# A change to a kernel

A Trainium2 kernel in Tile for eight cores. Each change is traced through the code before it is run; then its result is given, and at the end why.

## The inputs

From the reference program:

~~~python
D_MODEL = 1024
BATCH = 1
SEQ = 1024
DEPTH = 1
ATT_HEADS = 8
ATT_QK_DIM = 64
ATT_V_DIM = 2 * ATT_QK_DIM
ATT_QK_WIDTH = ATT_HEADS * 2 * ATT_QK_DIM
ATT_WIDTH = ATT_HEADS * ATT_V_DIM
Q_BLOCK = 128
REL_BUCKETS = 32
REL_MAX_DIST = 128
SSM_INNER = 2 * D_MODEL
SSM_HEAD_DIM = 64
SSM_HEADS = SSM_INNER // SSM_HEAD_DIM
SSM_GROUPS = 8
SSM_HEADS_PER_GROUP = SSM_HEADS // SSM_GROUPS
SSM_STATE = 128
SSM_CONV = 4
SSM_CHUNK = 256
SSM_CONV_DIM = SSM_INNER + 2 * SSM_GROUPS * SSM_STATE
N_BRANCH = 2
EPS = 1e-6
SPLITS = (ATT_QK_WIDTH, ATT_QK_WIDTH, ATT_WIDTH, ATT_WIDTH,
          SSM_INNER, SSM_CONV_DIM, SSM_HEADS, N_BRANCH * D_MODEL)
D_IN_PROJ = sum(SPLITS)
SPLIT_IDX = [int(v) for v in np.cumsum(SPLITS)[:-1]]
kernel_name = "hybrid_diffattn_mamba2_gated_parallel"
~~~

The reference program's inputs, by name, type and shape, before any split over the cores:

~~~text
x: bfloat16 [1, 1024, 1024]
g_pre: bfloat16 [1, 1024]
w_in: bfloat16 [1, 1024, 12320]
att_lambda_q1: bfloat16 [1, 64]
att_lambda_k1: bfloat16 [1, 64]
att_lambda_q2: bfloat16 [1, 64]
att_lambda_k2: bfloat16 [1, 64]
att_subln_g: bfloat16 [1, 128]
rel_bias: bfloat16 [32, 8]
conv_w: bfloat16 [1, 4, 4096]
conv_b: bfloat16 [1, 4096]
dt_bias: bfloat16 [1, 32]
a_log: bfloat16 [1, 32]
d_skip: bfloat16 [1, 32]
ssm_norm_g: bfloat16 [1, 2048]
w_att_proj: bfloat16 [1, 1024, 1024]
w_ssm_proj: bfloat16 [1, 2048, 1024]
w_out: bfloat16 [1, 1024, 1024]
g_post: bfloat16 [1, 1024]
~~~

## The kernel

This version passes the check below.

~~~python
import math
import ml_dtypes
import numpy as np
import concourse.bass as bass
from concourse import mybir
from concourse.libnrt import PhysicalAddress, logical_to_physical_core_id
from concourse.replica_groups import get_dma_mask_from_physical
BF = mybir.dt.bfloat16
F32 = mybir.dt.float32
AF = mybir.ActivationFunctionType
OP = mybir.AluOpType
AX = mybir.AxisListType
GROUPS = [list(range(8))]
EPS = 1e-6
NEG = -1e30
P = 128
LAMBDA_INIT = 0.8 - 0.6 * math.exp(-0.3 * 0)
OFF_Q, OFF_K, OFF_V, OFF_G = 0, 1024, 2048, 3072
OFF_Z, OFF_XS, OFF_B, OFF_C = 4096, 6144, 8192, 9216
OFF_DT, OFF_M = 10240, 10272
def input_shard_spec():
    return {}
def _bucket(n):
    nf = np.maximum(n, 1).astype(np.float32)
    large = 16 + (np.log(nf / np.float32(16)) / np.float32(math.log(8.0)) * np.float32(16)).astype(np.int32)
    large = np.minimum(large, 31)
    return np.where(n < 16, n, large)
def _constants():
    i = np.arange(P)
    ident = np.eye(P)
    flip = np.eye(P)[::-1]
    cbm = np.where(i[None, :] >= i[:, None], 0.25, 0.0)
    neg = np.where(i[None, :] >= i[:, None], 0.0, NEG)
    ones = np.ones((P, P))
    sel = np.zeros((P, 32))
    for r in range(96):
        sel[r, r % 32] = 1.0
    packed = np.concatenate([ident, flip, cbm, neg, ones, sel], axis=1)
    tri = np.where(i[None, :] >= i[:, None], 1.0, 0.0)
    packed32 = np.concatenate([tri, np.ones((P, P))], axis=1)
    m = np.arange(384)
    dist = 255 - m
    oh = np.zeros((33, 384))
    ok = dist >= 0
    b = _bucket(np.maximum(dist, 0))
    oh[b[ok], m[ok]] = 1.0
    oh[31, ok] -= 1.0
    oh[32, ~ok] = NEG
    return (
        packed.astype(np.float32).astype(ml_dtypes.bfloat16),
        packed32.astype(np.float32),
        oh.astype(np.float32).astype(ml_dtypes.bfloat16),
    )
def _routes(arm):
    me = arm.logical % 8
    base = arm.logical - me
    res = []
    for r in range(8):
        phys = logical_to_physical_core_id(base + r, arm.node_id_4)
        res.append((PhysicalAddress.from_phys(phys), get_dma_mask_from_physical(int(arm) % 128, phys)))
    return me, res
def _gather0(tc, every, mine, stream=None):
    with tc.collective(replica_groups=GROUPS, shared_outs=[every], sems=7, stream=stream) as cc:
        for arm in tc.SwitchCoreId([mybir.EngineType.Pool], n=128):
            me, routes = _routes(arm)
            if me:
                pa, mask = routes[0]
                cc.remote_dma_fused([bass.RemoteDMATransfer(
                    dma_engine_mask=mask,
                    src=mine,
                    dst=bass.Dst(every[:, me, :], rid=pa.rid, pnc=pa.pnc, write_sem=cc.sems[me - 1].sem),
                )])
            else:
                cc.wait_entry_barrier(synchronizes=[every])
                for r in range(1, 8):
                    cc.wait_inc(cc.sems[r - 1], bin(routes[r][1]).count("1"), acquire=[every[:, r, :]])
def kernel(tc, ins, outs):
    nc = tc.nc
    ins = {k: v[:] for k, v in ins.items()}
    pid = nc.partition_id()
    V, S, G, T = nc.vector, nc.scalar, nc.gpsimd, nc.tensor
    cbf_np, cf_np, oh_np = _constants()
    cbf_d = nc.inline_tensor(cbf_np, name="cbf")
    cf_d = nc.inline_tensor(cf_np, name="cf")
    oh_d = nc.inline_tensor(oh_np, name="oh")
    gvec_d = nc.dram_tensor("gvec", [1, 384], BF)
    x = ins["x"][0]
    w_in = ins["w_in"][0]
    out = outs[0][0]
    with (
        tc.sbuf_pool(name="cst", bufs=1) as cst,
        tc.sbuf_pool(name="wk", bufs=2) as wk,
        tc.psum_pool(name="ps", bufs=2) as ps,
        tc.psum_pool(name="ps1", bufs=1) as ps1,
        tc.psum_pool(name="ps4", bufs=4) as ps4,
    ):
        def mm(name="mm"):
            return ps.tile([P, 512], F32, name=name, tag="mm")
        def sm(shape, dt=F32, name="sm"):
            return ps1.tile(shape, dt, name=name, tag="sm")
        def tp(shape, dt=BF, name="tp"):
            return ps1.tile(shape, dt, name=name, tag="tp")
        with tc.block(schedule_with_timeline_sim=True):
            order = tc.manual_schedule(engines={mybir.EngineType.SP, mybir.EngineType.Pool})
            order.__enter__()
            SP, POOL = mybir.EngineType.SP, mybir.EngineType.Pool
            wr = w_in.rearrange("(k p) n -> p k n", p=P)
            def wslice(off, width):
                return wr[:, :, off:off + 8 * width][:, :, bass.ds(pid * width, width)]
            def crow(ap, off, width):
                return ap[:, off:off + 8 * width][:, bass.ds(pid * width, width)]
            x_sb = cst.tile([P, 8, 1024], BF, name="x_sb", tag="x16")
            gpr = cst.tile([8, P], BF, name="gpr")
            cbf = cst.tile([P, 672], BF, name="cbf")
            ident, flip = cbf[:, 0:128], cbf[:, 128:256]
            cbmask, negm = cbf[:, 256:384], cbf[:, 384:512]
            ones_bf, sel = cbf[:, 512:640], cbf[0:96, 640:672]
            cf = cst.tile([P, 256], F32, name="cf")
            tri, ones_f = cf[:, 0:128], cf[:, 128:256]
            w_big = cst.tile([P, 8, 1284], BF, name="w_big", tag="w20")
            w_q, w_k, w_vgd = w_big[:, :, 0:128], w_big[:, :, 128:256], w_big[:, :, 256:516]
            w_xbc, w_z = w_big[:, :, 516:1028], w_big[:, :, 1028:1284]
            rows = cst.tile([32, P], BF, name="rows")
            relc = cst.tile([33, 1], BF, name="relc")
            oh = cst.tile([33, 384], BF, name="oh")
            mhalf = cst.tile([P, 8], F32, name="mhalf")
            qz = cst.tile([P, 2, 1024], BF, name="qz", tag="qz4")
            lamv = cst.tile([P, 4, 64], BF, name="lamv")
            brow = cst.tile([P, 12], BF, name="brow")
            cbrow = cst.tile([P, 512], BF, name="cbrow")
            uT = cst.tile([P, 4, 1027], BF, name="uT", tag="u8")
            gsb = cst.tile([1, 384], BF, name="gsb")
            hank = cst.tile([P, 256], BF, name="hank")
            w_m = [cst.tile([P, 8, 1024], BF, name=f"w_m{j}", tag="x16" if j == 0 else "w_m1") for j in range(2)]
            w_ssm = cst.tile([P, 16, 1024], BF, name="w_ssm")
            x_own = cst.tile([64, 2, 1024], BF, name="x_own")
            xr = x.rearrange("(i p) d -> p i d", p=P)
            cw, cb_in = ins["conv_w"][0], ins["conv_b"]
            V.memset(relc[:], 1.0)
            V.memset(rows[:], 0.0)
            V.memset(qz[64:128, 0, :], 0.0)
            V.memset(qz[0:64, 1, :], 0.0)
            V.memset(cbrow[:], 0.0)
            V.memset(uT[:, :, 0:3], 0.0)
            for j in range(2):
                nc.scalar.dma_start(out=x_sb[:, j, :], in_=xr[:, j, :])
            G.memset(mhalf[:], -0.5)
            nc.gpsimd.dma_start(out=relc[0:32, :], in_=ins["rel_bias"][:, bass.ds(pid, 1)])
            nc.gpsimd.dma_start(out=rows[8:12, :], in_=crow(cw, 2048, 128))
            nc.gpsimd.dma_start(out=rows[12:16, :], in_=crow(cw, 3072, 128))
            for blk in range(2):
                nc.gpsimd.dma_start(out=rows[4 * blk:4 * blk + 4, :], in_=crow(cw, 0, 256)[:, blk * P:(blk + 1) * P])
            nc.sync.dma_start(out=ident, in_=cbf_d[:, 0:128])
            nc.sync.dma_start(out=oh[:], in_=oh_d[:])
            for j in range(2, 4):
                nc.sync.dma_start(out=x_sb[:, j, :], in_=xr[:, j, :])
            nc.sync.dma_start(out=gpr[:], in_=ins["g_pre"].rearrange("a (b c) -> (a b) c", c=P))
            nc.sync.dma_start(out=w_q, in_=wslice(OFF_Q, 128))
            nc.sync.dma_start(out=w_k, in_=wslice(OFF_K, 128))
            bank = ps1.tile([P, 512], F32, name="bank", tag="sm")
            warm = bank[:, 0:128]
            for j in range(44):
                T.matmul(warm, ident, ident, start=j == 0, stop=j == 43)
            gp_ps = tp([P, 8])
            T.transpose(gp_ps[:], gpr[:], ident[0:8, 0:8])
            gpre = cst.tile([P, 8], F32, name="gpre")
            V.tensor_copy(gpre[:], gp_ps[:])
            gps = bank[0:1, 0:384]
            T.matmul(gps, relc[:], oh[:], start=True, stop=True)
            S.copy(gsb[:], gps)
            for j in range(2):
                nc.sync.dma_start(out=x_sb[:, 4 + 2 * j:6 + 2 * j, :], in_=xr[:, 4 + 2 * j:6 + 2 * j, :])
            nc.sync.dma_start(out=gvec_d[:], in_=gsb[:])
            nc.sync.dma_start(out=w_vgd[:, :, 0:128], in_=wslice(OFF_V, 128))
            nc.sync.dma_start(out=w_vgd[:, :, 128:256], in_=wslice(OFF_G, 128))
            base = gvec_d[:]
            han_ap = bass.AP(base.tensor, base.offset, [[1, P], [1, 256]])
            nc.sync.dma_start(out=hank[:], in_=han_ap)
            nc.sync.dma_start(out=cbf[:, 128:672], in_=cbf_d[:, 128:672])
            for j, nm in enumerate(("dt_bias", "a_log", "d_skip")):
                nc.sync.dma_start(out=brow[:, 4 * j:4 * j + 4], in_=ins[nm][:, bass.ds(pid * 4, 4)].to_broadcast([P, 4]))
            nc.sync.dma_start(out=w_vgd[:, :, 256:260], in_=wslice(OFF_DT, 4))
            nc.sync.dma_start(out=w_xbc[:, :, 384:512], in_=wslice(OFF_C, 128))
            nc.sync.dma_start(out=w_xbc[:, :, 256:384], in_=wslice(OFF_B, 128))
            nc.sync.dma_start(out=w_xbc[:, :, 0:256], in_=wslice(OFF_XS, 256))
            nc.sync.dma_start(out=cbrow[0:1, 0:256], in_=crow(cb_in, 0, 256))
            nc.sync.dma_start(out=cbrow[0:1, 256:384], in_=crow(cb_in, 2048, 128))
            nc.sync.dma_start(out=cbrow[0:1, 384:512], in_=crow(cb_in, 3072, 128))
            nc.sync.dma_start(out=cf[:], in_=cf_d[:])
            nc.sync.dma_start(out=w_z, in_=wslice(OFF_Z, 256))
            for g in range(2):
                nc.sync.dma_start(out=x_own[:, g, :], in_=x[512 * g:512 * g + 512, :][bass.ds(pid * 64, 64), :])
            for j in range(2):
                nc.sync.dma_start(out=w_m[j][:], in_=wr[:, :, OFF_M + 1024 * j:OFF_M + 1024 * j + 1024])
            for j in range(2):
                nc.sync.dma_start(out=w_ssm[:, 8 * j:8 * j + 8], in_=ins["w_ssm_proj"][0].rearrange("(k p) n -> p k n", p=P)[:, 8 * j:8 * j + 8])
            xss = cst.tile([P, 8], F32, name="xss")
            xrs = cst.tile([P, 8], F32, name="xrs")
            hT = cst.tile([P, 8, 1024], BF, name="hT", tag="h16")
            kT = cst.tile([P, 1024], BF, name="kT")
            v_sb = cst.tile([P, 8, P], BF, name="v_sb")
            gs = cst.tile([P, 8, P], BF, name="gs")
            dtr = cst.tile([P, 8, 4], F32, name="dtr")
            def norm_half(h):
                tiles = [ps4.tile([P, 2, 512], BF, name="tx", tag="S") for _ in range(4)]
                for pair in range(2):
                    i0 = 4 * h + 2 * pair
                    junk = wk.tile([P, 1024], BF, name="junk", tag="p0")
                    S.activation(junk[:], x_sb[:, i0, :], AF.Square, accum_out=xss[:, i0:i0 + 1])
                    junk2 = wk.tile([P, 1024], BF, name="junk2", tag="am")
                    if h:
                        S.activation(junk2[:], x_sb[:, i0 + 1, :], AF.Square, accum_out=xss[:, i0 + 1:i0 + 2])
                    else:
                        V.tensor_tensor_reduce(junk2[:], x_sb[:, i0 + 1, :], x_sb[:, i0 + 1, :], 1.0, 0.0, OP.mult, OP.add, xss[:, i0 + 1:i0 + 2])
                    V.tensor_scalar(xrs[:, i0:i0 + 2], xss[:, i0:i0 + 2], 1.0 / 1024, EPS, OP.mult, OP.add)
                    G.tensor_tensor(xrs[:, i0:i0 + 2], xrs[:, i0:i0 + 2], mhalf[:, 0:2], OP.pow)
                    for i in (i0, i0 + 1):
                        xn = wk.tile([P, 1024], BF, name="xn", tag="p1")
                        V.tensor_scalar(xn[:], x_sb[:, i, :], xrs[:, i:i + 1], None, OP.mult)
                        c = (i % 4) * P
                        for k in range(8):
                            T.transpose(tiles[k // 2][:, k % 2, c:c + P], xn[:, k * P:(k + 1) * P], ident)
                for k in range(8):
                    dst = hT[:, k, h * 512:h * 512 + 512]
                    if k % 3 == 1:
                        S.activation(dst, tiles[k // 2][:, k % 2, :], AF.Copy, scale=gpre[:, k:k + 1])
                    else:
                        V.tensor_scalar(dst, tiles[k // 2][:, k % 2, :], gpre[:, k:k + 1], None, OP.mult)
            def qk_half(h):
                sl = slice(h * 512, h * 512 + 512)
                pq = mm()
                for k in range(8):
                    T.matmul(pq[:], w_q[:, k, :], hT[:, k, sl], start=k == 0, stop=k == 7)
                V.tensor_scalar(qz[0:64, 0, sl], pq[0:64, :], 0.125, None, OP.mult)
                S.mul(qz[64:128, 1, sl], pq[64:128, :], 0.125)
                pk = mm()
                for k in range(8):
                    T.matmul(pk[:], w_k[:, k, :], hT[:, k, sl], start=k == 0, stop=k == 7)
                S.copy(kT[:, sl], pk[:])
            def vgd(i):
                pv = mm()
                for k in range(8):
                    T.matmul(pv[:, 0:260], hT[:, k, i * P:(i + 1) * P], w_vgd[:, k, :], start=k == 0, stop=k == 7)
                S.copy(v_sb[:, i, :], pv[:, 0:128])
                th = wk.tile([P, P], BF, name="thg")
                S.activation(th[:], pv[:, 128:256], AF.Tanh, scale=0.5)
                V.scalar_tensor_tensor(gs[:, i, :], th[:], 1.0, pv[:, 128:256], OP.add, OP.mult)
                V.tensor_tensor(dtr[:, i, :], pv[:, 256:260], brow[:, 0:4], OP.add)
            hTo = cst.tile([P, 8, 2, 64], BF, name="hTo")
            sendA = cst.tile([P, 8, 3, 64], BF, name="sendA")
            sendO = cst.tile([P, 8, 64], BF, name="sendO")
            sendY = cst.tile([P, 8, 2, 64], BF, name="sendY")
            recvA = cst.tile([P, 8, 192], BF, name="recvA")
            recvO = cst.tile([P, 8, 64], BF, name="recvO")
            recvY = cst.tile([P, 8, 128], BF, name="recvY")
            def attend(i):
                n = (i + 1) * P
                pr = []
                st = wk.tile([P, 16], F32, name="st")
                for c in range(2):
                    pc = wk.tile([P, 1024], BF, name=f"p{c}", tag=f"p{c}")
                    sps = []
                    for a in range(0, n, 512):
                        e = min(n, a + 512)
                        lo = max(a, n - 256)
                        sp = ps4.tile([P, 512], F32, name="sp", tag="S")
                        T.matmul(sp[:, 0:e - a], qz[:, c, i * P:(i + 1) * P], kT[:, a:e], start=True, stop=lo >= e)
                        if lo < e:
                            T.matmul(sp[:, lo - a:e - a], flip, hank[:, 256 - n + lo:256 - n + e], start=False, stop=True)
                        j = 2 * len(sps) + c
                        V.tensor_reduce(st[:, j:j + 1], sp[:, 0:e - a], AX.X, OP.max, negate=True)
                        sps.append((sp, a, e))
                    nm = st[:, c:c + 1]
                    if len(sps) == 2:
                        nm = st[:, 4 + c:5 + c]
                        V.tensor_tensor(nm, st[:, c:c + 1], st[:, 2 + c:3 + c], OP.min)
                    for j, (sp, a, e) in enumerate(sps):
                        q = 6 + 2 * j + c
                        S.activation(pc[:, a:e], sp[:, 0:e - a], AF.Exp, bias=nm, accum_out=st[:, q:q + 1])
                    pr.append(pc)
                s0, s1 = st[:, 6:7], st[:, 7:8]
                if n > 512:
                    V.tensor_tensor(st[:, 10:12], st[:, 6:8], st[:, 8:10], OP.add)
                    s0, s1 = st[:, 10:11], st[:, 11:12]
                V.reciprocal(st[:, 12:13], s1)
                V.scalar_tensor_tensor(st[:, 12:13], st[:, 12:13], s0, nlam, OP.mult, OP.mult)
                am = wk.tile([P, 1024], BF, name="am", tag="am")
                V.scalar_tensor_tensor(am[:, 0:n], pr[1][:, 0:n], st[:, 12:13], pr[0][:, 0:n], OP.mult, OP.add)
                apx = tp([P, 8, P])
                aT = wk.tile([P, 8, P], BF, name="aT")
                for kb in range(i + 1):
                    T.transpose(apx[:, kb, :], am[:, kb * P:(kb + 1) * P], ident)
                S.copy(aT[:, 0:i + 1, :], apx[:, 0:i + 1, :])
                po = bank[:, 0:128]
                for kb in range(i + 1):
                    T.matmul(po, aT[:, kb, :], v_sb[:, kb, :], start=kb == 0, stop=kb == i)
                osq = wk.tile([P, P], BF, name="osq")
                S.activation(osq[:], po, AF.Square, scale=P ** -0.5, accum_out=st[:, 13:14])
                V.scalar_tensor_tensor(st[:, 14:15], s0, EPS, s0, OP.mult, OP.mult)
                V.tensor_tensor(st[:, 14:15], st[:, 14:15], st[:, 13:14], OP.add)
                G.tensor_tensor(st[:, 15:16], st[:, 14:15], mhalf[:, 0:1], OP.pow)
                og = wk.tile([P, P], BF, name="og")
                V.scalar_tensor_tensor(og[:], po, st[:, 15:16], gs[:, i, :], OP.mult, OP.mult)
                ot = bank[:, 128:192].bitcast(BF)
                T.transpose(ot, og[:], ident)
                od = sendA[:, 2 * i:2 * i + 2, 0, :] if i < 4 else sendO[:, 2 * i - 8:2 * i - 6, :]
                V.tensor_scalar(od, ot.rearrange("p (a b) -> p a b", a=2), sg[:], None, OP.mult)
            bc = cst.tile([P, 2, 1024], BF, name="bc")
            BT, CT = bc[:, 0, :], bc[:, 1, :]
            btk = cst.tile([P, 8, P], BF, name="btk")
            def xbc_half(h):
                sl = slice(h * 512, h * 512 + 512)
                for blk in (3, 2, 0, 1):
                    pu = mm()
                    for k in range(8):
                        T.matmul(pu[:], w_xbc[:, k, blk * P:(blk + 1) * P], hT[:, k, sl], start=k == 0, stop=k == 7)
                    S.copy(uT[:, blk, 3 + h * 512:3 + h * 512 + 512], pu[:])
                for blk in (3, 2):
                    pc = mm()
                    for tap in range(4):
                        T.matmul(pc[:], diag[:, 4 * blk + tap, :], uT[:, blk, tap + h * 512:tap + h * 512 + 512], start=tap == 0, stop=False)
                    T.matmul(pc[:].rearrange("p (a b) -> p a b", a=4), cbrow[:, blk * P:(blk + 1) * P], ones_bf.unsqueeze(1).to_broadcast([P, 4, P]), start=False, stop=True)
                    th = wk.tile([P, 512], BF, name="thc")
                    S.activation(th[:], pc[:], AF.Tanh, scale=0.5)
                    V.scalar_tensor_tensor(bc[:, blk - 2, sl], th[:], 1.0, pc[:], OP.add, OP.mult)
                bps2 = tp([P, 4, P])
                for i in range(4):
                    T.transpose(bps2[:, i, :], BT[:, (4 * h + i) * P:(4 * h + i + 1) * P], ident)
                S.copy(btk[:, 4 * h:4 * h + 4, :], bps2[:])
            zs = cst.tile([P, 8, 256], BF, name="zs")
            state = cst.tile([P, 4, 64], F32, name="state")
            def bc64(ap):
                return ap.unsqueeze(2).to_broadcast([P, 4, 64])
            def zproj(i):
                pz = mm()
                for k in range(8):
                    T.matmul(pz[:, 0:256], hT[:, k, i * P:(i + 1) * P], w_z[:, k, :], start=k == 0, stop=k == 7)
                th = wk.tile([P, 256], BF, name="thz")
                S.activation(th[:], pz[:, 0:256], AF.Tanh, scale=0.5)
                V.scalar_tensor_tensor(zs[:, i, :], th[:], 1.0, pz[:, 0:256], OP.add, OP.mult)
            stbs = {}
            def chunk(i):
                sb = ps4.tile([P, 512], F32, name="sb", tag="S")
                sa = ps4.tile([P, 512], F32, name="sa", tag="S")
                px, pcb, pl = sb[:, 0:256], sb[:, 256:384], sa[:]
                py, pst, off = sa[:, 0:256], sb[:, 0:256], sb[:, 256:512]
                tk = slice(i * P, i * P + P)
                T.matmul(px, ones_bf, cbrow[:, 0:256], start=True, stop=False)
                for blk in range(2):
                    for tap in range(4):
                        T.matmul(px[:, blk * P:(blk + 1) * P], uT[:, blk, tap + i * P:tap + i * P + P], diag[:, 4 * blk + tap, :], start=False, stop=blk == 1 and tap == 3)
                th = wk.tile([P, 256], BF, name="thx")
                S.activation(th[:], px, AF.Tanh, scale=0.5)
                xs = wk.tile([P, 4, 64], BF, name="xs")
                V.scalar_tensor_tensor(xs[:].rearrange("p a b -> p (a b)"), th[:], 1.0, px, OP.add, OP.mult)
                XE = wk.tile([P, 4, 64], BF, name="XE")
                G.tensor_tensor(XE[:], xs[:], bc64(xe[:, i, :]), OP.mult)
                X = wk.tile([P, 4, 64], BF, name="X")
                V.tensor_tensor(X[:], xs[:], bc64(xw[:, i, :]), OP.mult)
                T.matmul(pcb, BT[:, tk], CT[:, tk], start=True, stop=True)
                cbt = wk.tile([P, P], BF, name="cbt")
                S.mul(cbt[:], pcb, 0.25)
                T.matmul(pl.rearrange("p (a b) -> p a b", a=4), ident, negm.unsqueeze(1).to_broadcast([P, 4, P]), start=True, stop=False)
                for h in range(4):
                    j = 4 * i + h
                    T.matmul(pl[:, h * P:(h + 1) * P], sel[:, j:j + 1].to_broadcast([96, P]), rh[:], start=False, stop=h == 3)
                L = wk.tile([P, 4, P], BF, name="L")
                for h in range(4):
                    j = 4 * i + h
                    S.activation(L[:, h, :], pl[:, h * P:(h + 1) * P], AF.Exp, bias=nacs[:, j:j + 1])
                if i > 0:
                    ead = wk.tile([P, 4, P], BF, name="ead")
                    idiag(ead[:], ea[:, i, :])
                    T.matmul(off, CT[:, tk], stbs[i - 1][:].rearrange("p a b -> p (a b)"), start=True, stop=True)
                    co = wk.tile([P, 4, 64], BF, name="co")
                    S.copy(co[:].rearrange("p a b -> p (a b)"), off)
                if i < 7:
                    T.matmul(pst, btk[:, i, :], XE[:].rearrange("p a b -> p (a b)"), start=True, stop=True)
                    stf = state[:].rearrange("p a b -> p (a b)")
                    if i == 0:
                        V.tensor_copy(stf, pst)
                    else:
                        G.tensor_tensor(state[:], state[:], bc64(etot[:, i, :]), OP.mult)
                        V.tensor_tensor(stf, stf, pst, OP.add)
                    stb = stbs[i] = wk.tile([P, 4, 64], BF, name="stb")
                    S.copy(stb[:].rearrange("p a b -> p (a b)"), stf)
                M = wk.tile([P, 4, P], BF, name="M")
                V.tensor_tensor(M[:], L[:], cbt[:].unsqueeze(1).to_broadcast([P, 4, P]), OP.mult)
                for h in range(4):
                    pyh = py[:, h * 64:h * 64 + 64]
                    T.matmul(pyh, dskd[:, h, :], xs[:, h, :], start=h == 0, stop=False)
                for h in range(4):
                    pyh = py[:, h * 64:h * 64 + 64]
                    T.matmul(pyh, M[:, h, :], X[:, h, :], start=False, stop=i == 0 and h == 3)
                if i > 0:
                    for h in range(4):
                        pyh = py[:, h * 64:h * 64 + 64]
                        T.matmul(pyh, ead[:, h, :], co[:, h, :], start=False, stop=h == 3)
                y2 = wk.tile([P, 256], BF, name="y2")
                V.tensor_tensor(y2[:], py, zs[:, i, :], OP.mult)
                ys = wk.tile([P, 256], BF, name="ys")
                sy = wk.tile([P, 2], F32, name="sy")
                S.activation(ys[:], y2[:], AF.Square, scale=1.0 / 16, accum_out=sy[:, 0:1])
                V.tensor_scalar(sy[:, 0:1], sy[:, 0:1], 4 * EPS, None, OP.add)
                G.tensor_tensor(sy[:, 1:2], sy[:, 0:1], mhalf[:, 0:1], OP.pow)
                yn = wk.tile([P, 256], BF, name="yn")
                V.tensor_scalar(yn[:], y2[:], sy[:, 1:2], None, OP.mult)
                yp = bank[:, 256 + 128 * (i % 2):384 + 128 * (i % 2)].bitcast(BF).rearrange("p (a b) -> p a b", a=2)
                for blk in range(2):
                    T.transpose(yp[:, blk, :], yn[:, blk * P:(blk + 1) * P], ident)
                yd = sendA[:, 2 * i:2 * i + 2, 1:3, :] if i < 4 else sendY[:, 2 * i - 8:2 * i - 6, :, :]
                for blk in range(2):
                    V.tensor_scalar(yd[:, :, blk, :], yp[:, blk, :].rearrange("p (a b) -> p a b", a=2), prm[:, 16 + blk:17 + blk], None, OP.mult)
            gate = cst.tile([P, 2, 2, 512], BF, name="gate")
            mf = cst.tile([P, 2, 512], BF, name="mf", tag="u8")
            fin = cst.tile([64, 2, 1024], BF, name="fin", tag="qz4")
            fs = cst.tile([64, 4], F32, name="fs")
            def gates(g, j):
                pg = mm()
                for ct in range(8):
                    for k in range(8):
                        T.matmul(pg[:, ct * 64:ct * 64 + 64], w_m[j][:, k, ct * P:ct * P + P], hTo[:, k, g, :], start=ct == 0 and k == 0, stop=ct == 7 and k == 7)
                S.activation(gate[:, g, j, :], pg[:], AF.Tanh, scale=0.5)
            def yatt(g):
                src = recvO if g else recvA
                pa = mm()
                for ct in range(8):
                    for k in range(8):
                        T.matmul(pa[:, ct * 64:ct * 64 + 64], w_att[:, k, ct * P:ct * P + P], src[:, k, 0:64], start=ct == 0 and k == 0, stop=ct == 7 and k == 7)
                V.scalar_tensor_tensor(mf[:, g, :], gate[:, g, 0, :], 1.0, pa[:], OP.add, OP.mult)
            mixT = cst.tile([P, 2, 8, 64], BF, name="mixT")
            def yssm(g, half):
                src, c0 = (recvY, 0) if g else (recvA, 64)
                pb = mm()
                for ct in range(4):
                    cc = 4 * half + ct
                    for k in range(16):
                        o = c0 + 64 * (k % 2)
                        T.matmul(pb[:, ct * 64:ct * 64 + 64], w_ssm[:, k, cc * P:cc * P + P], src[:, k // 2, o:o + 64], start=ct == 0 and k == 0, stop=ct == 3 and k == 15)
                sl = slice(256 * half, 256 * half + 256)
                mb = wk.tile([P, 256], BF, name="mb", tag="thz")
                V.scalar_tensor_tensor(mb[:], gate[:, g, 1, sl], 1.0, pb[:, 0:256], OP.add, OP.mult)
                V.tensor_tensor(mixT[:, g, 4 * half:4 * half + 4, :].rearrange("p a b -> p (a b)"), mb[:], mf[:, g, sl], OP.add)
            def wout(g):
                uT = wk.tile([P, 8, 64], BF, name="uTo", tag="am")
                sq = wk.tile([P, 8, 64], BF, name="sqo", tag="p0")
                pfs = [mm(), mm()]
                for half in range(2):
                    pf = pfs[half]
                    for ct in range(4):
                        cc = 4 * half + ct
                        for k in range(8):
                            T.matmul(pf[:, ct * 64:ct * 64 + 64], w_out[:, k, cc * P:cc * P + P], mixT[:, g, k, :], start=ct == 0 and k == 0, stop=ct == 3 and k == 7)
                    hs = slice(4 * half, 4 * half + 4)
                    V.tensor_tensor(uT[:, hs, :], pf[:, 0:256].rearrange("p (a b) -> p a b", a=4), prm[:, 20 + 4 * half:24 + 4 * half].unsqueeze(2).to_broadcast([P, 4, 64]), OP.mult)
                    S.activation(sq[:, hs, :], pf[:, 0:256].rearrange("p (a b) -> p a b", a=4), AF.Square, scale=1.0 / 32)
                up = tp([P, 8, P])
                for ct in range(8):
                    T.transpose(up[0:64, ct, :], uT[:, ct, :], ident)
                ss = bank[0:64, 192 + g:193 + g]
                for ct in range(8):
                    T.matmul(ss, sq[:, ct, :], ones_bf[:, 0:1], start=ct == 0, stop=ct == 7)
                V.tensor_scalar(fs[:, 2 * g:2 * g + 1], ss, 4 * EPS, None, OP.add)
                return up
            def finish(g, up):
                rs = fs[:, 2 * g + 1:2 * g + 2]
                G.tensor_tensor(rs, fs[:, 2 * g:2 * g + 1], mhalf[0:64, 0:1], OP.pow)
                V.scalar_tensor_tensor(fin[:, g, 0:512], up[0:64, 0:4, :].rearrange("p a b -> p (a b)"), rs, x_own[:, g, 0:512], OP.mult, OP.add)
                sc = wk.tile([64, 512], BF, name="sc", tag="thc")
                S.activation(sc[:], up[0:64, 4:8, :].rearrange("p a b -> p (a b)"), AF.Copy, scale=rs)
                V.tensor_tensor(fin[:, g, 512:1024], sc[:], x_own[:, g, 512:1024], OP.add)
            def low(f, *a):
                with tc.high_priority(offset=-300):
                    f(*a)
            norm_half(0)
            nc.gpsimd.dma_start(out=rows[16:18, :], in_=crow(ins["ssm_norm_g"], 0, 256).rearrange("a (b c) -> (a b) c", c=P))
            nc.gpsimd.dma_start(out=rows[18:19, :], in_=ins["att_subln_g"])
            nc.gpsimd.dma_start(out=rows[20:28, :], in_=ins["g_post"].rearrange("a (b c) -> (a b) c", c=P))
            for j, nm in enumerate(("att_lambda_q1", "att_lambda_k1", "att_lambda_q2", "att_lambda_k2")):
                nc.gpsimd.dma_start(out=lamv[:, j, :], in_=ins[nm].to_broadcast([P, 64]))
            lam = cst.tile([P, 4], F32, name="lam")
            lscr = cst.tile([P, 64], F32, name="lscr")
            for j in range(2):
                V.tensor_tensor_reduce(lscr[:], lamv[:, 2 * j, :], lamv[:, 2 * j + 1, :], 1.0, 0.0, OP.mult, OP.add, lam[:, j:j + 1])
            S.activation(lam[:, 0:2], lam[:, 0:2], AF.Exp)
            V.tensor_tensor(lam[:, 2:3], lam[:, 1:2], lam[:, 0:1], OP.subtract)
            V.tensor_scalar(lam[:, 3:4], lam[:, 2:3], LAMBDA_INIT, None, OP.subtract)
            nlam = lam[:, 3:4]
            qk_half(0)
            for i in range(4): vgd(i)
            norm_half(1)
            prow_ps = tp([P, 32])
            T.transpose(prow_ps[:], rows[:], ident[0:32, 0:32])
            prm = cst.tile([P, 32], F32, name="prm")
            V.tensor_copy(prm[:], prow_ps[:])
            sg = cst.tile([P, 1], F32, name="sg")
            V.tensor_scalar(sg[:], prm[:, 18:19], 0.5 * (1.0 - LAMBDA_INIT), None, OP.mult)
            diag = cst.tile([P, 16, P], BF, name="diag")
            for j in (12, 13, 14, 15, 8, 9, 10, 11, 0, 1, 2, 3, 4, 5, 6, 7):
                G.tensor_scalar(diag[:, j, :], ident, prm[:, j:j + 1], None, OP.mult)
            order.__exit__(None, None, None)
            order = tc.manual_schedule(engines={mybir.EngineType.SP})
            order.__enter__()
            attend(0)
            attend(1)
            qk_half(1)
            for i in range(4, 8): vgd(i)
            for g in range(2):
                G.tensor_copy(hTo[:, :, g, :], hT[:, :, 512 * g:512 * g + 512][:, :, bass.ds(pid * 64, 64)])
            dt = cst.tile([P, 8, 4], F32, name="dt")
            S.activation(dt[:], dtr[:], AF.Softplus)
            aneg = cst.tile([P, 4], F32, name="aneg")
            S.activation(aneg[:], brow[:, 4:8], AF.Exp)
            adt = cst.tile([P, 8, 4], F32, name="adt")
            V.scalar_tensor_tensor(adt[:], dt[:], -1.0, aneg[:].unsqueeze(1).to_broadcast([P, 8, 4]), OP.mult, OP.mult)
            adt3 = cst.tile([P, 96], F32, name="adt3")
            adtf = adt[:].rearrange("p a b -> p (a b)")
            for r in range(3):
                V.tensor_copy(adt3[:, 32 * r:32 * r + 32], adtf)
            acp = bank[:, 192:256]
            T.matmul(bank[:, 192:224], tri, adtf, start=True, stop=True)
            T.matmul(bank[:, 224:256], ones_f, adtf, start=True, stop=True)
            acs = cst.tile([P, 64], F32, name="acs")
            V.tensor_copy(acs[:], acp)
            nacs = cst.tile([P, 32], F32, name="nacs")
            V.tensor_scalar(nacs[:], acs[:, 0:32], -1.0, None, OP.mult)
            eat = cst.tile([P, 64], F32, name="eat")
            S.activation(eat[:], acs[:], AF.Exp)
            ea = eat[:, 0:32].rearrange("p (a b) -> p a b", b=4)
            etot = eat[:, 32:64].rearrange("p (a b) -> p a b", b=4)
            dte = cst.tile([P, 32], F32, name="dte")
            V.tensor_tensor(dte[:], acs[:, 32:64], acs[:, 0:32], OP.subtract)
            S.activation(dte[:], dte[:], AF.Exp)
            xw = cst.tile([P, 8, 4], F32, name="xw")
            V.tensor_scalar(xw[:], dt[:], 0.5, None, OP.mult)
            xe = cst.tile([P, 8, 4], F32, name="xe")
            V.scalar_tensor_tensor(xe[:].rearrange("p a b -> p (a b)"), dte[:], 0.125, dt[:].rearrange("p a b -> p (a b)"), OP.mult, OP.mult)
            dsk = cst.tile([P, 4], F32, name="dsk")
            V.tensor_scalar(dsk[:], brow[:, 8:12], 0.5, None, OP.mult)
            def idiag(out_ap, ap):
                G.tensor_tensor(out_ap, ident.unsqueeze(1).to_broadcast([P, 4, P]), ap.unsqueeze(2).to_broadcast([P, 4, P]), OP.mult)
            dskd = cst.tile([P, 4, P], BF, name="dskd")
            idiag(dskd[:], dsk[:])
            rps = bank[0:96, 256:384]
            T.matmul(rps, adt3[:], tri, start=True, stop=True)
            rf = cst.tile([96, P], F32, name="rf")
            V.tensor_copy(rf[:], rps)
            rh = cst.tile([96, P], BF, name="rh")
            V.tensor_copy(rh[:], rf[:])
            V.tensor_tensor(rf[:], rf[:], rh[:], OP.subtract)
            rm = cst.tile([96, P], BF, name="rm")
            V.tensor_copy(rm[:], rf[:])
            V.tensor_tensor(rf[:], rf[:], rm[:], OP.subtract)
            V.tensor_copy(rh[32:64, :], rm[32:64, :])
            V.tensor_copy(rh[64:96, :], rf[64:96, :])
            attend(2)
            attend(3)
            xbc_half(0)
            attend(4)
            zproj(0)
            zproj(1)
            chunk(0)
            attend(5)
            chunk(1)
            xbc_half(1)
            attend(6)
            low(zproj, 2)
            low(zproj, 3)
            chunk(2)
            for i in range(4, 8): low(zproj, i)
            chunk(3)
            w_att = cst.tile([P, 8, 1024], BF, name="w_att", tag="w20")
            nc.sync.dma_start(out=w_att[:], in_=ins["w_att_proj"][0].rearrange("(k p) n -> p k n", p=P))
            w_out = cst.tile([P, 8, 1024], BF, name="w_out", tag="h16")
            nc.sync.dma_start(out=w_out[:], in_=ins["w_out"][0].rearrange("(k p) n -> p k n", p=P))
            with tc.collective(replica_groups=GROUPS, shared_outs=[recvA[:], recvO[:], recvY[:]], sems=3) as cc:
                def exchange(j, dst, src):
                    inc = cc.remote_dma_broadcast_einops(dst, src, remote_sem=cc.sems[j], rearrange="R P S F -> S P R F")
                    cc.wait_inc(cc.sems[j], inc, acquire=[dst])
                exchange(0, recvA[:], sendA[:].rearrange("p a b c -> p a (b c)"))
                attend(7)
                exchange(1, recvO[:], sendO[:])
                for g in range(2):
                    for j in range(2): low(gates, g, j)
                chunk(4)
                chunk(5)
                low(yatt, 0)
                for half in range(2): low(yssm, 0, half)
                chunk(6)
                chunk(7)
                exchange(2, recvY[:], sendY[:].rearrange("p a b c -> p a (b c)"))
            up = wout(0)
            finish(0, up)
            yatt(1)
            for half in range(2): yssm(1, half)
            up = wout(1)
            order.__exit__(None, None, None)
        order = tc.manual_schedule(engines={POOL, SP})
        order.__enter__()
        every = [w_m[g][0:64] for g in range(2)]
        _gather0(tc, every[0], fin[:, 0, :])
        finish(1, up)
        _gather0(tc, every[1], fin[:, 1, :], "second")
        nc.sync.dma_start(out=out[0:64, :], in_=fin[:, 0, :])
        nc.sync.dma_start(out=out[64:512, :].rearrange("(r p) d -> p r d", p=64), in_=every[0][:, 1:8, :])
        nc.sync.dma_start(out=out[512:576, :], in_=fin[:, 1, :])
        for r in (1, 4, 2, 5, 3, 6, 7):
            nc.sync.dma_start(out=out[512 + r * 64:576 + r * 64, :], in_=every[1][:, r, :])
        order.__exit__(None, None, None)
~~~

## The check

Each version is built for the chip and then run in the instruction-level simulator with its race detector on. The run must end, and the outputs must be finite and agree with the reference within bounds. A version can fail by a data race, a semaphore race, a deadlock, NaN or inf, wrong values, a read of memory that it has not written, or a refusal by the build. The simulator fills memory that was never written with NaN and refuses most reads of bytes that still belong to an earlier tile. Tile gives a tile its slot at its first write; tiles of one tag take their slots in the order in which the code first writes them, while other ready work may be reordered; a deadlock over slots is found when the kernel is built.

## Change 1, to the kernel above

~~~diff
--- before.py
+++ after.py
@@ -339,12 +339,9 @@
                 S.activation(th[:], pz[:, 0:256], AF.Tanh, scale=0.5)
                 V.scalar_tensor_tensor(zs[:, i, :], th[:], 1.0, pz[:, 0:256], OP.add, OP.mult)
             stbs = {}
-            def chunk(i):
-                sb = ps4.tile([P, 512], F32, name="sb", tag="S")
-                sa = ps4.tile([P, 512], F32, name="sa", tag="S")
-                px, pcb, pl = sb[:, 0:256], sb[:, 256:384], sa[:]
-                py, pst, off = sa[:, 0:256], sb[:, 0:256], sb[:, 256:512]
-                tk = slice(i * P, i * P + P)
+            xdone = {}
+            def xconv(i):
+                px = mm()[:, 0:256]
                 T.matmul(px, ones_bf, cbrow[:, 0:256], start=True, stop=False)
                 for blk in range(2):
                     for tap in range(4):
@@ -357,6 +354,14 @@
                 G.tensor_tensor(XE[:], xs[:], bc64(xe[:, i, :]), OP.mult)
                 X = wk.tile([P, 4, 64], BF, name="X")
                 V.tensor_tensor(X[:], xs[:], bc64(xw[:, i, :]), OP.mult)
+                xdone[i] = xs, XE, X
+            def chunk(i):
+                xs, XE, X = xdone.pop(i)
+                sb = ps4.tile([P, 512], F32, name="sb", tag="S")
+                sa = ps4.tile([P, 512], F32, name="sa", tag="S")
+                pcb, pl = sb[:, 256:384], sa[:]
+                py, pst, off = sa[:, 0:256], sb[:, 0:256], sb[:, 256:512]
+                tk = slice(i * P, i * P + P)
                 T.matmul(pcb, BT[:, tk], CT[:, tk], start=True, stop=True)
                 cbt = wk.tile([P, P], BF, name="cbt")
                 S.mul(cbt[:], pcb, 0.25)
@@ -421,9 +426,11 @@
                     for k in range(8):
                         T.matmul(pg[:, ct * 64:ct * 64 + 64], w_m[j][:, k, ct * P:ct * P + P], hTo[:, k, g, :], start=ct == 0 and k == 0, stop=ct == 7 and k == 7)
                 S.activation(gate[:, g, j, :], pg[:], AF.Tanh, scale=0.5)
+            def big(g):
+                return ps4.tile([P, 512], F32, name="tail", tag="S") if g else mm()
             def yatt(g):
                 src = recvO if g else recvA
-                pa = mm()
+                pa = big(g)
                 for ct in range(8):
                     for k in range(8):
                         T.matmul(pa[:, ct * 64:ct * 64 + 64], w_att[:, k, ct * P:ct * P + P], src[:, k, 0:64], start=ct == 0 and k == 0, stop=ct == 7 and k == 7)
@@ -431,7 +438,7 @@
             mixT = cst.tile([P, 2, 8, 64], BF, name="mixT")
             def yssm(g, half):
                 src, c0 = (recvY, 0) if g else (recvA, 64)
-                pb = mm()
+                pb = big(g)
                 for ct in range(4):
                     cc = 4 * half + ct
                     for k in range(16):
@@ -444,7 +451,7 @@
             def wout(g):
                 uT = wk.tile([P, 8, 64], BF, name="uTo", tag="am")
                 sq = wk.tile([P, 8, 64], BF, name="sqo", tag="p0")
-                pfs = [mm(), mm()]
+                pfs = [big(1), big(1)]
                 for half in range(2):
                     pf = pfs[half]
                     for ct in range(4):
@@ -553,22 +560,26 @@
             V.tensor_tensor(rf[:], rf[:], rm[:], OP.subtract)
             V.tensor_copy(rh[32:64, :], rm[32:64, :])
             V.tensor_copy(rh[64:96, :], rf[64:96, :])
+            xbc_half(0)
+            xconv(0)
+            zproj(0)
             attend(2)
+            chunk(0)
+            xconv(1)
             attend(3)
-            xbc_half(0)
+            zproj(1)
+            chunk(1)
+            xconv(2)
             attend(4)
-            zproj(0)
-            zproj(1)
-            chunk(0)
+            zproj(2)
+            xbc_half(1)
+            chunk(2)
+            xconv(3)
+            zproj(3)
             attend(5)
-            chunk(1)
-            xbc_half(1)
-            attend(6)
-            low(zproj, 2)
-            low(zproj, 3)
-            chunk(2)
             for i in range(4, 8): low(zproj, i)
             chunk(3)
+            xconv(4)
             w_att = cst.tile([P, 8, 1024], BF, name="w_att", tag="w20")
             nc.sync.dma_start(out=w_att[:], in_=ins["w_att_proj"][0].rearrange("(k p) n -> p k n", p=P))
             w_out = cst.tile([P, 8, 1024], BF, name="w_out", tag="h16")
@@ -578,15 +589,20 @@
                     inc = cc.remote_dma_broadcast_einops(dst, src, remote_sem=cc.sems[j], rearrange="R P S F -> S P R F")
                     cc.wait_inc(cc.sems[j], inc, acquire=[dst])
                 exchange(0, recvA[:], sendA[:].rearrange("p a b c -> p a (b c)"))
+                attend(6)
+                chunk(4)
+                xconv(5)
+                low(gates, 0, 0)
                 attend(7)
                 exchange(1, recvO[:], sendO[:])
-                for g in range(2):
-                    for j in range(2): low(gates, g, j)
-                chunk(4)
                 chunk(5)
+                xconv(6)
+                low(gates, 0, 1)
+                chunk(6)
+                xconv(7)
+                for j in range(2): low(gates, 1, j)
                 low(yatt, 0)
                 for half in range(2): low(yssm, 0, half)
-                chunk(6)
                 chunk(7)
                 exchange(2, recvY[:], sendY[:].rearrange("p a b c -> p a (b c)"))
             up = wout(0)
~~~

### Trace

1. The hunks, in diff order.
 - `chunk(i)` is split. `xconv(i)` now makes `px` in `mm()[:, 0:256]` (tag `mm`, 2 banks) and writes `xs`, `XE`, `X` (tag slots of `wk`, 2 each).
 - `xdone[i]` hands those three tiles to `chunk(i)`. `sb`/`sa` (tag `S`, 4 banks) keep `pcb`, `pl`, `py`, `pst`, `off`.
 - `big(g)` gives a tag `S` tile for g=1 and `mm()` for g=0. `yatt` and `yssm` call `big(g)`, and `wout` calls `big(1)` twice.
 - The schedule before the collective is reordered: `xbc_half(0)`, `xconv(0)`, `zproj(0)` come before `attend(2)`, and `attend(6)` leaves this part.
 - The schedule inside the collective is reordered: `attend(6)`, the later chunks with their `xconv`, and the four `gates` are interleaved.

2. Is each piece called once, with its producer first? The `xconv`/`chunk` sequence is x0, c0, x1, c1, x2, c2, x3, c3, x4, c4, x5, c5, x6, c6, x7, c7. Every `xdone.pop(i)` therefore finds its key. `zproj` 0, 1, 2, 3 each precede their chunk, and 4 to 7 are written before `chunk(3)`. `attend` runs 2, 3, 4, 5, then 6, 7. No index is lost or doubled.

3. Does `xconv` read columns of `uT` not yet written? It reads `uT[:, blk, tap + i*P : tap + i*P + P]`. For i=0 that is 0 to 130: 0 to 2 come from the memset and 3 to 130 from `xbc_half(0)`, which writes 3 to 514. For i=3 the last column is 3+384+127 = 514, exactly the end of half 0. For i=4 it is 512 to 642, where 515 onward needs `xbc_half(1)`, written before `chunk(2)`. For i=7 the end is 3+896+127 = 1026, the last column. `diag`, `xe`, `xw` and `cbrow` are all produced before `xbc_half(0)` in the new order. Every byte has a writer.

4. Do `BT`, `CT` and `btk` keep up? `chunk(3)` uses columns 384 to 511, from half 0. `chunk(4)` uses 512 to 639 and `btk[:, 4]`, from half 1, already written. `stbs[i-1]` is still made by the preceding chunk; tag `stb` has two slots, and `chunk(i)` writes stb i after reading i-1. This closes.

5. Can the two slots of `xs`, `XE`, `X` jam? `xconv(2)` wants the slots of x0. Their last readers are in `chunk(0)`: `dskd` matmuls for `xs`, M matmuls for `X`, the `pst` matmul for `XE`. `chunk(0)` is written before `xconv(1)`, so the release precedes the request in code. At trip 7, x7 wants the slots of x5, read by `chunk(5)`, also earlier. `XE` of 7 has no reader and no successor. `thx` is consumed within `xconv`.

6. Is the accumulation of `px` intact in its new bank? `T.matmul(px, ones_bf, cbrow[:, 0:256], start=True, stop=False)` covers all 256 columns and the full partition range, then eight matmuls with start=False add 128-column pieces, the last at blk 1, tap 3. The Trainium skill's PSUM page says a first matmul clears the whole 2 KiB bank, and this tile has the bank to itself, so no other group is cleared. In `sb`, `pcb`, `off` and `pst` are single matmuls each with start=True. `off` overlays `pcb` at 256:384, and `S.mul(cbt[:], pcb, 0.25)` precedes it as a tracked read. One bank has one complete group at a time.

7. The shared `bank`: does an interleaved `yp` transpose clear the bits of an open `po` group? `po` sums i+1 matmuls into columns 0:128, and `yp` transposes write 256:512 of the same bank, clearing its bits by the same page. With `chunk(0)` between `attend(2)` and `attend(3)` the pairs differ from before. Both are TensorE writes into one tile, and same-bank TensorE pairs keep queue order in the tracker, hence the code's order. `po` of `attend(3)` follows `yp` of `chunk(0)` as a whole. Reads by VectorE and ScalarE of that bank are serialized as cross-engine pairs.

8. Can tag `mm` deadlock? The order inside the collective is x5, gates(0,0), x6, gates(0,1), x7, gates(1,0), gates(1,1), yatt(0), yssm(0,0), yssm(0,1). The `gates` need only `hTo` and `w_m`, whose loads are on SP; `w_m[0]` waits for `x_sb`, finished in `norm_half`. Low-priority gates may delay x6 but depend on nothing later.

9. `mf` takes the slot of `uT` (tag `u8`, one buffer). Could `yatt(0)` hold a `mm` bank waiting for `uT` while an `xconv` wants that bank? The last reader of `uT` is now `xconv(7)`, which is written before `low(yatt, 0)`. So its `mm` tile is taken before `pa`, and `uT` is free by the time `mf` needs it. The cycle would need an `xconv` after `yatt(0)`, and there is none.

10. Tag `S` at the tail: `chunk(7)` takes two, `wout(0)` two, `yatt(1)` one, `yssm(1)` two, `wout(1)` two. `wout(0)` needs `mixT[:, 0]` from `yssm(0)`, which uses `mm` and `recvA`. All of these are earlier in code. Each `S` tile is drained by reads in its own function. `attend` takes up to four at n > 512, as two per c, and each is read by its reduce and its Exp. The total stays 2 + 1 + 1 + 4 = 8 banks.

11. The sends. `exchange(0)` reads `sendA`, written by attends 0 to 3 and chunks 0 to 3, all before it. `exchange(1)` reads `sendO`, written by attends 4 to 7; `attend(6)` and `attend(7)` precede it. `exchange(2)` reads `sendY`, written by chunks 4 to 7, then complete. Each uses its own semaphore `cc.sems[j]`, unchanged. All cores run the same order, so Pool waits on a peer's send that does not wait on this core's later work.

12. The reused weights: `w_att` overlays `w_big`, whose last readers are `zproj` 4 to 7 and `xbc_half(1)`; `w_out` overlays `hT`, read by the same and by the `hTo` copies. All of these stand before the two loads, so the SP order holds no cycle.

13. Operands: `px` and the `big` tiles are read by ScalarE and VectorE only, one PSUM input each; `XE` on GpSimd reads SBUF `xs` and `xe`. These are legal.

14. Weighing: no fault was found. The riskiest new access is `mm` in `xconv` against the `u8` reuse by `mf`, closed by `xconv(7)` standing before `low(yatt, 0)`. The forecast is a pass.

Verdict before the run: it passes the check (chance of passing: 87 in 100).

### Result

The version passed the check.

## Why change 1 passed

A near version read memory that it had not written, or went out of bounds:

~~~text
concourse.bass_interp.WorkerFailure: Worker process crashed during simulation: 1 (exit code 1), 2 (exit code 1), 3 (exit code 1), 4 (exit code 1), 5 (exit code 1), 6 (exit code 1), 7 (exit code 1), 8 (exit code 1)
Worker 1 raised RuntimeError: Attempt to read data for sbuf tensor zs_252 (id: 43) accessed memory that's uninitialized
(The other workers' errors are in this exception's `raised`, and on stderr.)
~~~

From that version to this one:

~~~diff
--- before.py
+++ after.py
@@ -365,8 +365,9 @@
                 T.matmul(pcb, BT[:, tk], CT[:, tk], start=True, stop=True)
                 cbt = wk.tile([P, P], BF, name="cbt")
-                V.tensor_tensor(cbt[:], pcb, cbmask, OP.mult)
+                S.mul(cbt[:], pcb, 0.25)
+                T.matmul(pl.rearrange("p (a b) -> p a b", a=4), ident, negm.unsqueeze(1).to_broadcast([P, 4, P]), start=True, stop=False)
                 for h in range(4):
                     j = 4 * i + h
-                    T.matmul(pl[:, h * P:(h + 1) * P], sel[:, j:j + 1].to_broadcast([96, P]), rh[:], start=h == 0, stop=h == 3)
+                    T.matmul(pl[:, h * P:(h + 1) * P], sel[:, j:j + 1].to_broadcast([96, P]), rh[:], start=False, stop=h == 3)
                 L = wk.tile([P, 4, P], BF, name="L")
                 for h in range(4):
@@ -390,5 +391,5 @@
                     S.copy(stb[:].rearrange("p a b -> p (a b)"), stf)
                 M = wk.tile([P, 4, P], BF, name="M")
-                V.scalar_tensor_tensor(M[:], L[:], 1.0, cbt[:].unsqueeze(1).to_broadcast([P, 4, P]), OP.min, OP.mult)
+                V.tensor_tensor(M[:], L[:], cbt[:].unsqueeze(1).to_broadcast([P, 4, P]), OP.mult)
                 for h in range(4):
                     pyh = py[:, h * 64:h * 64 + 64]
@@ -562,9 +563,9 @@
             xbc_half(0)
             xconv(0)
+            zproj(0)
             attend(2)
             chunk(0)
             xconv(1)
             attend(3)
-            zproj(0)
             zproj(1)
             chunk(1)
~~~

The near version broke the order of `zproj` against `chunk`. Late in its body `chunk(i)` runs `V.tensor_tensor(y2[:], py, zs[:, i, :], OP.mult)`, and the only writer of `zs[:, i, :]` is `zproj(i)`. The rule comes from the code and the check: a VectorE read of a tile must have a writer earlier in the written order, because a dependency is recorded against accesses already traced, and such a read of unwritten memory is refused.

Change 1 moves `chunk(0)` up to just after `attend(2)`. What keeps it right is `zproj(0)`, standing after `xconv(0)` and before `attend(2)`. For trips 1 and 2 `zproj(1)` and `zproj(2)` stand before their chunks, and 3 to 7 are all written before `chunk(3)`.

The near version had `zproj(0)` after `attend(3)`, hence after `chunk(0)`. The first trip then read `zs[:, 0, :]` with no earlier writer. The message names `zs_252` as uninitialized. It does not print the instruction, but `y2` is the only reader of `zs` in the code, and `chunk(0)` the only trip written before its `zproj`. In the kernel before change 1, `zproj(0)` and `zproj(1)` preceded `chunk(0)`.

The trace in hindsight. The forecast was right. Step 2 decided it: "`zproj` 0, 1, 2, 3 each precede their chunk" is exactly what the near version broke, though the step did not name `zs` or the `y2` read. Step 14 put the main risk at `mf` and `xconv(7)` instead.

Step 11 is false in "so Pool waits on a peer's send": by default `cc.wait_inc` executes nothing and holds no engine; this core's later accesses of the `acquire` buffer wait for the count. Step 7's two TensorE accesses to one bank get queue order only. The pass shows that the schedule that was built gave values within bounds.

The columns in step 3 (130, 514, 642, 1026) and the bank sum 2 + 1 + 1 + 4 = 8 in step 10 recount correctly. The pass settles the slot doubts of steps 5, 8, 9 and 10 in the build and simulator; the chip was not run.

To carry over. When a software-pipelined body is split and moved earlier in a hand-written schedule, list every tile its later part reads and check, for the first trip above all, that the writing call stands earlier in the code.
